# A change to a kernel

A Trainium2 kernel in raw Bass. Each change is traced through the code before it is run; then its result is given, and at the end why.

## The inputs

From the reference program:

~~~python
D_MODEL = 1024
BATCH = 1
SEQ = 512
DEPTH = 1
HEAD_DIM = 64
N_BRANCHES = 4
BRANCH_WIDTH = D_MODEL // 4
A_HEADS = BRANCH_WIDTH // HEAD_DIM
A_PATTERNS = ((128, 1), (512, 4), (2048, 16))
A_BLOCK = 128
B_HEADS = BRANCH_WIDTH // HEAD_DIM
B_LATENT = D_MODEL // 16
IDX_HEADS = 8
IDX_DIM = 32
TOPK_MAX = 256
TOPK_DIV = 4
Q_BLOCK = 128
C_HEADS = 4
C_KEY_DIM = 32
C_VAL_DIM = BRANCH_WIDTH // C_HEADS
C_GATE_RANK = 16
C_GATE_TAU = 16.0
C_CHUNK = 64
D_HEADS = 4
D_HEAD_SIZE = BRANCH_WIDTH // D_HEADS
D_DECAY_RANK = 16
D_ICLR_RANK = 16
D_GATE_RANK = 32
D_GN_EPS = 64e-5
D_IN_WIDTH = 3 * BRANCH_WIDTH + D_DECAY_RANK + D_ICLR_RANK + D_GATE_RANK
RPB_BUCKETS = 32
RPB_MAX_DIST = 2048
RPB_HEADS = A_HEADS + B_HEADS
MOE_GROUPS = 4
MOE_PER_GROUP = 8
MOE_EXPERTS = MOE_GROUPS * MOE_PER_GROUP
MOE_TOPK = 2
MOE_HIDDEN = 256
DN_ALPHA = (2 * DEPTH) ** 0.25
DN_BETA = (8 * DEPTH) ** -0.25
LN_EPS = 1e-5
IN_WIDTH = sum(w for _, w in IN_SPLITS)
DEPTH_2 = 2
GRID_W = 64
def setup_inputs(seed=0):
    out = dict(first_inputs(seed))
    for name, value in second_inputs(seed + 1).items():
        if name != "x":
            out[name + "_2"] = value
    return out
def setup_inputs(seed=0):
    import zlib
    import numpy as np
    out = dict(_drawn_inputs(seed))
    spreads = {}
    factors = {'b_kv_gain': 3.473,
     'c_norm_gain': 3.212,
     'd_w2': 3.517,
     'd_a0': 3.596,
     'd_k_k': 8.0,
     'd_k_a': 3.297,
     'd_gn_w': 4.162,
     'd_gn_b': 8.0,
     'router_g_bias': 6.278,
     'router_e_bias': 6.493,
     'norm_mem_g_2': 8.0,
     'ret_norm_g_2': 6.73,
     'pool_scale_2': 4.256,
     'na_q_norm_g_2': 8.0,
     'na_k_norm_g_2': 8.0,
     'na_rpb_2': 56.615,
     'mem_q_norm_g_2': 8.0,
     'mem_k_norm_g_2': 8.0,
     'norm_ffn_g_2': 2.965}
    for name, (base, spread) in spreads.items():
        noise = np.random.default_rng([zlib.crc32(name.encode()), seed]).standard_normal(out[name].shape)
        drawn = base * np.exp(spread * noise) if base else spread * noise
        out[name] = __import__('jax').numpy.asarray(drawn.astype(out[name].dtype))
    for name, factor in factors.items():
        out[name] = (out[name] * factor).astype(out[name].dtype)
    return out
~~~

## The kernel

This version passes the check below. Parts that the changes do not touch are left out, as marked.

~~~python
import math
from contextlib import ExitStack, contextmanager
import numpy as np
import concourse.bass as bass
from concourse import mybir
F32 = mybir.dt.float32
F32R = mybir.dt.float32r
ALU = mybir.AluOpType
ACT = mybir.ActivationFunctionType
AX = mybir.AxisListType
SEQ, D, FF, LAYERS, EXPERTS = 512, 1024, 2816, 2, 32
KT = D // 128
# ... lines 13 to 29 left out
LATE_GATES = (1, 4, 7)
EARLY = [u for u in range(4 * KT) if u % 8 not in LATE_GATES]
# ... lines 32 to 62 left out
        self.hi = self.lo = None
        self.zero = ctx.enter_context(nc.sbuf_tensor("w_zero", [128, 1], F32))
        self.loaded = [ctx.enter_context(nc.semaphore(f"w_loaded{s}")) for s in range(SLOTS)]
        self.rounded = ctx.enter_context(nc.semaphore("w_rounded"))
# ... lines 67 to 69 left out
        self.n_loaded = 0
# ... lines 71 to 75 left out
    def plan(self, n_blocks):
        self.want = self.blocks + n_blocks
        started = -(-self.want // 16)
        self.to_split = started + 1
        self.to_load = started + 3
        if self.limit is not None:
            self.to_split, self.to_load = min(self.to_split, self.limit), min(self.to_load, self.limit)
    def load(self, sp, upto=None):
        for c in range(self.n_loaded, self.to_load if upto is None else upto):
            if c >= SLOTS:
                sp.wait_ge(self.split, self.turn + (c - SLOTS + 1))
            sp.dma_start(self.raw[:, c % SLOTS, :], self.dram[self.turn + (self.skipped + c), :, :]).then_inc(
                self.loaded[c % SLOTS], 16)
        self.n_loaded = max(self.n_loaded, self.to_load)
# ... lines 90 to 107 left out
    def subtract(self, engine, upto=None):
# ... lines 109 to 128 left out
    def product(self, pe, out, moving, start, stop):
        hi, lo = self.take(pe)
        self.released(pe.matmul(out, hi, moving[0], start=start, stop=False))
        pe.matmul(out, hi, moving[1], start=False, stop=False)
        return pe.matmul(out, lo, moving[0], start=False, stop=stop)
    def product_tm(self, pe, outs, still, n, start, stop):
        hi, lo = self.take(pe, n)
        for out, (sh, sl) in zip(outs, still):
            self.released(pe.matmul(out, sh, hi, start=start, stop=False))
            pe.matmul(out, sh, lo, start=False, stop=False)
            last = pe.matmul(out, sl, hi, start=False, stop=stop)
        return last
# ... lines 141 to 144 left out
class EarlyGates:
    def __init__(self, k, nc, ctx, first_chunk, tiles, banks, out):
        self.k, self.first, self.tiles, self.banks, self.out = k, first_chunk, tiles, banks, out
        self.loaded = [ctx.enter_context(nc.semaphore(f"gate_w_loaded{s}")) for s in range(2)]
        self.x_in = ctx.enter_context(nc.semaphore("gate_x_in"))
        self.made = ctx.enter_context(nc.semaphore("gate_made"))
# ... lines 151 to 153 left out
    def load(self, sp, chunk):
        sp.dma_start(self.k.ws.raw[:, chunk % 2, :], self.k.ws.dram[self.first + chunk, :, :]).then_inc(
            self.loaded[chunk % 2], 16)
# ... lines 157 to 176 left out
    def copy(self, act, n):
        for j in range(self.n_copied, self.n_copied + n):
            act.wait_ge(self.made, j + 1)
            if j >= 2:
                act.wait_ge(self.stored[j % 2], 16 * (j // 2))
            act.activation(self.rows[:, j % 2, :], self.k.bank[self.banks[j]][:, :], ACT.Copy).then_inc(self.copied, 1)
        self.n_copied += n
    def move(self, sp, n):
        for j in range(self.n_stored, self.n_stored + n):
            sp.wait_ge(self.copied, j + 1)
            sp.dma_start(self.out[j, :, :], self.rows[:, j % 2, :]).then_inc(self.stored[j % 2], 16)
            if j % 2 and j // 2 + 2 < self.tiles // 2:
                self.load(sp, j // 2 + 2)
        self.n_stored += n
# ... lines 191 to 203 left out
        sems = [ctx.enter_context(nc.semaphore(n)) for n in names]
# ... lines 205 to 220 left out
def const(k, name, rows=slice(0, 128)):
    return k.consts[rows, CONST[name]:CONST[name] + _widths[name]]
# ... lines 223 to 239 left out
    def tensor(pe, t, zeroed, consts_in, x_in, rounded_x, split_x):
        pe.wait_ge(split_x, t + 1)
# ... lines 242 to 253 left out
    return names, dict(scalar=scalar, gpsimd=gpsimd, tensor=tensor, vector=vector)
def project(k, tiles, out, token_major, moving=None, n_moving=SEQ, first=None, aside=None):
    ws = k.ws
# ... lines 257 to 274 left out
        def _(act):
            if "scalar" in first_run:
                first_run["scalar"](act, *first_sems)
            if "scalar" in aside_run:
                aside_run["scalar"](act, *aside_sems)
# ... lines 280 to 318 left out
        def _(pool):
            if "gpsimd" in first_run:
                first_run["gpsimd"](pool, *first_sems)
            ws.divide(pool)
# ... lines 323 to 326 left out
def norm_programs(k, src, gain, bias, eps, mean, buffers, hi=None, lo=None, out=None, n=SEQ, loads=()):
    ones = const(k, "ones")
    sq, y, rstd, mu, cent = buffers
# ... lines 330 to 346 left out
    def tensor(pe, t, summed, mean_ready, centred, squared, square_used, log_ready, rstd_ready, scaled,
               rounded, tile_done, order, loads_in):
        pe.wait_ge(tile_done, t + 1)
# ... lines 350 to 360 left out
        act.activation(rstd, rstd, ACT.Exp, scale=-0.5).then_inc(rstd_ready, 1)
# ... lines 362 to 400 left out
    return names, dict(sync=sync, tensor_start=tensor_start, tensor=tensor, scalar=scalar, vector=vector)
# ... lines 402 to 411 left out
    def tensor(pe, t, scaled, rounded, tile_done, loads_in):
        pe.wait_ge(tile_done, t + 1)
    def gpsimd(pool, scaled, rounded, tile_done, loads_in):
        pool.wait_ge(tile_done, KT)
    def scalar(act, scaled, rounded, tile_done, loads_in):
        for t in range(KT):
            act.wait_ge(scaled, t + 1)
            act.activation(k.xh[:, t, :], buffer[:, t % 3, :], ACT.Identity, scale=gain(t)).then_inc(rounded, 1)
# ... lines 420 to 431 left out
    return names, dict(sync=sync, sync_end=sync_end, tensor_start=tensor_start, tensor=tensor, scalar=scalar,
                       vector=vector, gpsimd=gpsimd)
GATES_AHEAD = 3
def merge_order(early):
    late = [u for u in range(4 * KT) if u not in early]
    out = [("gate", u) for u in late[:GATES_AHEAD]]
    for u in range(4 * KT):
        out.append(("branch", u))
        if u in late and late.index(u) + GATES_AHEAD < len(late):
            out.append(("gate", late[late.index(u) + GATES_AHEAD]))
    return out
def merge(k, scale_residual, x_dram=None, early=(), early_dram=None, eps=None):
    ws = k.ws
# ... lines 445 to 456 stand in the diff
                    sp.dma_start(k.res[:, :, :], x_dram).then_inc(x_in, 16)
                ws.load(sp)
                if x_dram is not None:
                    sp.wait_ge(x_in, 16)
            @block.tensor
            def _(pe):
                for what, u in merge_order(early):
# ... lines 464 to 471 left out
                    else:
                        n = u % 4
                        if u < 4:
                            pe.wait_ge(branch_split, 2 * n + 2)
                        else:
                            pe.wait_ge(banks_free, u - 3)
                        for c in range(2):
# ... lines 479 to 484 stand in the diff
                    act.dma_start(ahead[:, e % 4, :], early_dram[e, :, :]).then_inc(ahead_in[e % 4], 16)
                for e in range(min(4, len(early))):
# ... lines 487 to 492 left out
                for u in range(4 * KT):
                    if u in early:
# ... lines 495 to 497 left out
                        if e >= 1 and e + 3 < len(early):
                            act.wait_ge(banks_free, early[e - 1] + 1)
                            ahead_load(e + 3)
                        continue
                    l = late.index(u)
                    act.wait_ge(gate_ready, l + 1)
# ... lines 504 to 509 stand in the diff
                if early:
                    ws.subtract(dve, first + 1)
                for t in range(KT):
                    dve.wait_ge(rounded, t + 1)
                    dve.tensor_tensor(yl[:, t, :], k.yb[:, t, :], yh[:, t, :].bitcast(F32), ALU.subtract).then_inc(
                        branch_split, 1)
                for dt in range(KT):
                    for n in range(4):
# ... lines 518 to 520 left out
                        dve.wait_ge(branch_ready, u + 1)
                        dve.tensor_tensor(part[:, 0 if n == 0 else 1, :], gate, k.bank[4 + u % 4][:, :],
                                          ALU.mult).then_inc(banks_free, 1)
                        dve.wait_ge(banks_free, u + 1)
                        if n == 3:
# ... lines 526 to 594 stand in the diff
               and a["pair"] == b["pair"] == s // 4 for s, (a, b) in enumerate(zip(units[0::2], units[1::2])))
    last_of_strip = {u["strip"]: i for i, u in enumerate(units)}
    with memory(k, att_p=(6, SEQ), att_s=(6, 4)) as (prob, small), \
            stage(k, "scores_ready", "biased", "exp_ready", "probs_ready", "turned", "turned_copied", "unit_done",
# ... lines 599 to 608 left out
        def _(sp):
            for s, (dst, src) in enumerate(strip_loads):
                if s >= 4:
                    sp.wait_ge(biased, last_of_strip[s - 4] + 1)
                sp.dma_start(dst, src).then_inc(strip_in[s % 4], 16)
# ... lines 614 to 620 stand in the diff
                if s < steps:
# ... lines 622 to 644 left out
                if w >= 0:
# ... lines 646 to 651 left out
                    for j in range(nj):
                        for i in (2 * w, 2 * w + 1):
                            u = units[i]
# ... lines 655 to 661 stand in the diff
            if kept:
                act.preload_act_table_set("natural_log_exp_and_others")
                for p in range(2):
                    act.activation(kept["work"][:, p, :], kept["rows"][p], ACT.Square).then_inc(kept_squared, 1)
            for s in range(steps + 4):
# ... lines 667 to 673 left out
                if s < steps:
                    for i in (2 * s, 2 * s + 1):
                        u = units[i]
                        act.wait_ge(biased, i + 1)
                        act.activation(prob[:, i % 6, 0:u["n"]], prob[:, i % 6, 0:u["n"]], ACT.Exp,
                                       bias=small[:, i % 6, 0:1], accum_out=small[:, i % 6, 1:2]).then_inc(exp_ready, 1)
# ... lines 680 to 686 left out
                w = s - 4
# ... lines 688 to 694 stand in the diff
            step = Order(dve, order)
            for s in range(steps + 1):
# ... lines 697 to 700 left out
                    step(dve.tensor_tensor(y, y, kept["work"][:, p, :], ALU.mult))
# ... lines 702 to 713 left out
                            step(dve.tensor_scalar(p, b, u["scale"], None, ALU.mult))
                        else:
                            step(dve.scalar_tensor_tensor(p, b, u["scale"], u["bias"], ALU.mult, ALU.add))
# ... lines 717 to 739 left out
    def tensor(pe, rows_in, bias_ready, bias_copied, bias_stored):
        pe.wait_ge(rows_in, 32)
        for j in range(2):
            pe.matmul(k.bank[2 + j][0:8, :], tab[0:34, :], rows[0:34, 512 * j:512 * j + 512], start=True,
                      stop=True).then_inc(bias_ready, 1)
    def vector(dve, rows_in, bias_ready, bias_copied, bias_stored):
        for j in range(2):
            dve.wait_ge(bias_ready, j + 1)
            dve.tensor_copy(out[0:8, 512 * j:512 * j + 512], k.bank[2 + j][0:8, :]).then_inc(bias_copied, 1)
    return names, dict(loads=loads, scalar=scalar, tensor=tensor, vector=vector)
def head_norm(k, jobs, gates=None):
    blk = const(k, "blk64")
# ... lines 752 to 756 left out
        def _(pe):
            for i, n in enumerate(width):
                pe.wait_ge(squared, i + 1)
                pe.matmul(k.bank[i][:, 0:n], blk, sq[:, i % 2, 0:n], start=True, stop=True).then_inc(summed, 1)
            if gates:
                gates.fill(pe, 8)
        @block.sync
        def _(sp):
            if gates:
                gates.move(sp, 1)
# ... lines 767 to 782 left out
        def _(dve):
            step = Order(dve, order)
            for i, n in enumerate(width):
                dve.wait_ge(rstd_ready, i + 1)
                jobs[i]["finish"](dve, step, r[:, i, 0:n]).then_inc(finished, 1)
                dve.wait_ge(finished, i + 1)
# ... lines 789 to 796 left out
        def _(pe):
            for i, (_, srcs) in enumerate(jobs):
                if i >= 2:
                    pe.wait_ge(turned_copied, i - 1)
                for j, s in enumerate(srcs):
                    last = pe.transpose(k.bank[i % 2][:, 128 * j:128 * j + 128], s, const(k, "ident"))
                last.then_inc(turned, 1)
        @block.vector
        def _(dve):
            for i, (out, srcs) in enumerate(jobs):
                dve.wait_ge(turned, i + 1)
                dve.tensor_copy(out, k.bank[i % 2][:, 0:128 * len(srcs)]).then_inc(turned_copied, 1)
def select_keys(k, pj, lowt, select):
    heads, keep = 8, 128
    with memory(k, ix_rel=(4, SEQ), ix_score=(3, SEQ), ix_top=(3, 8)) as (rel, score, top), \
# ... lines 812 to 815 left out
        def _(pe):
            for u, (i, h) in enumerate(units):
                if u >= 4:
                    pe.wait_ge(rel_ready, u - 3)
                rows = slice(32 * (h % 4), 32 * (h % 4) + 32)
# ... lines 821 to 831 stand in the diff
                act.wait_ge(score_ready, u + 1)
                if u >= 4:
                    act.wait_ge(rel_used, u - 3)
# ... lines 835 to 841 stand in the diff
                n = 128 * i + 128
# ... lines 843 to 873 left out
    yb = k.yb
# ... lines 875 to 908 left out
        def _(pe):
            for i, (_, lhs, rhs, _) in enumerate(jobs):
                if i >= 2:
                    pe.wait_ge(product_copied, i - 1)
                pe.matmul(k.bank[i % 2][:, 0:rhs.shape[-1]], lhs, rhs, start=True, stop=True).then_inc(
                    product_ready, 1)
# ... lines 915 to 933 left out
            def _(pe):
                pe.matmul(k.bank[0][:, :], k.mats1[96:112, 0:128], pj[96:112, T1["low"], :], start=True,
                          stop=True).then_inc(gate_ready, 1)
                k.gates.fill(pe, 16)
            @block.sync
            def _(sp):
                k.gates.move(sp, 2)
# ... lines 941 to 981 left out
            def _(act):
                for p in range(2):
                    g = pj[:, T1["cg"] + p, :]
                    act.activation(g, g, ACT.Silu).then_inc(silu_ready, 1)
# ... lines 986 to 1039 left out
def mixer_d(k, pj, av, cv):
# ... lines 1041 to 1054 left out
    with memory(k, tl=(SEQ,), zs=(2, 4)) as (tl, zs):
        with stage(k, "vector_order") as (block, order):
            @block.tensor
            def _(pe):
                k.gates.fill(pe, 16)
            @block.scalar
            def _(act):
                k.gates.copy(act, 2)
            @block.sync
            def _(sp):
                k.gates.move(sp, 2)
# ... lines 1066 to 1095 left out
            def _(sp):
                k.gates.move(sp, 2)
# ... lines 1098 to 1112 left out
        with stage(k, "squared", "summed", "norm_ready", "exponent_ready", "exps_ready", "exps_used",
# ... lines 1114 to 1125 left out
            def _(sp):
                k.gates.move(sp, 3)
                k.gates.end(sp)
            @block.scalar
            def _(act):
                for p in range(2):
                    act.activation((tl[:, :], sh)[p], kk[p], ACT.Square).then_inc(squared, 1)
# ... lines 1133 to 1138 stand in the diff
                    act.activation(e_up, cw[p], ACT.Exp, scale=-1.0).then_inc(exps_ready, 1)
# ... lines 1140 to 1146 stand in the diff
                dve.wait_ge(summed, 2)
                for p in range(2):
# ... lines 1149 to 1187 left out
            def _(pe):
                for p in range(2):
                    pe.matmul(k.bank[p][:, :], const(k, "blk64"), y[p], start=True, stop=True).then_inc(
                        mean_ready, 1)
            @block.vector
            def _(dve):
                step = Order(dve, order)
                for p in range(2):
                    dve.wait_ge(mean_ready, p + 1)
                    step(dve.scalar_tensor_tensor(y[p], k.bank[p][:, :], -1.0 / 64, y[p], ALU.mult, ALU.add))
# ... lines 1198 to 1209 left out
    rows = [slice(64 * (h % 2), 64 * (h % 2) + 64) for h in range(4)]
# ... lines 1211 to 1217 left out
    before = lambda c, n: SETS * (c // 2) + n
# ... lines 1219 to 1231 left out
        def _(sp):
            k.ws.to_load = k.ws.n_loaded + SLOTS
            k.ws.load(sp)
# ... lines 1235 to 1397 left out
    ws = k.ws
# ... lines 1399 to 1401 left out
    ws.skipped, ws.limit = EARLY_CHUNKS + EXPERTS * MOE_CHUNKS, None
    ws.plan(0)
    ws.to_load = c0 + SLOTS
    ident, ones, up, numbers = const(k, "ident"), const(k, "ones"), const(k, "up"), const(k, "count")
    route_bias = k.mats1[:, 512:548]
    four = lambda name: const(k, name).rearrange("p (q e) -> p q e", q=4)
    norm_names = norm_programs(k, k.res, gain1, bias1, k.eps[:, 0:1], True, (None,) * 5, out=k.res)[0]
# ... lines 1409 to 1445 left out
        silu, mid, hid = small[0:2], small[2:4], small[4:6]
# ... lines 1447 to 1703 left out
            dve.wait_ge(norm_sems[norm_names.index("tile_done")], KT)
# ... lines 1705 to 1839 left out
def prepare(k, i, par, eps, pj, rv, nv, mk, mv, work, lgam, bias_dram):
    ws = k.ws
# ... lines 1842 to 1844 left out
    heads = [(pj[:, T2[n] + p, :], par(g)) for n, g in (("nq", "naq"), ("nk", "nak"), ("mq", "memq")) for p in range(2)]
# ... lines 1846 to 1848 left out
    sq, r = k.yb[:, 0:2, :], k.yb[:, 2:4, :]
    cos, sin, turned = (k.yb[:, j, :] for j in (4, 5, 6))
    mem_sum, mem_rstd = k.yb[:, 7, 0:256], k.yb[:, 7, 256:512]
    key_sq = [k.yb[:, 0, 256 * p:256 * p + 256] for p in range(2)]
    key_r = [k.yb[:, 1, 256 * p:256 * p + 256] for p in range(2)]
    rotate, blk, ones = const(k, "rotate"), const(k, "blk64"), const(k, "ones")
# ... lines 1855 to 1857 left out
    with memory(k, made=(2, 512), tab=(60,), region=(4 * n_pad,), memh=("r", KT, 256),
# ... lines 1859 to 1862 left out
        sums = region[:, 2 * n_pad:4 * n_pad].rearrange("p (a n) -> p a n", n=n_pad)
        norm_names, norm = scale_programs(k, lambda t: par("mix", t), scaled)
        with stage(k, "mats_in", "mem_in", "tables_in", "strips_in", "share_in", "tab_in", "sel_in0", "sel_in1",
# ... lines 1866 to 1895 left out
            def _(pool):
                norm["gpsimd"](pool, *norm_sems)
                ws.subtract(pool)
            @block.tensor
            def _(pe):
                def head_sum(t):
                    pe.wait_ge(head_squared, t + 1)
                    if t >= 2:
                        pe.wait_ge(head_log, t - 1)
                    pe.matmul(k.bank[4 + t % 2][:, :], blk, sq[:, t % 2, :], start=True, stop=True).then_inc(
                        head_summed, 1)
# ... lines 1907 to 1920 left out
                for j in range(T2_TILES):
                    if j >= 4:
                        pe.wait_ge(product_copied, j - 3)
                    for t in range(KT):
                        if j == 0:
                            norm["tensor"](pe, t, *norm_sems)
                        last = ws.product(pe, k.bank[j % 4][:, :], (k.xh[:, t, :], k.xl[:, t, :]), t == 0, t == KT - 1)
                    last.then_inc(product_ready, 1)
# ... lines 1929 to 1942 stand in the diff
                        pe.wait_ge(bias_copied, 8)
# ... lines 1944 to 1971 stand in the diff
                norm["scalar"](act, *norm_sems)
                ws.round(act, chunk0 + 1)
                act.wait_ge(mem_in, 16)
                act.wait_ge(norm_sems[norm_names.index("tile_done")], KT)
# ... lines 1976 to 2024 left out
                for p in range(2):
                    act.wait_ge(keys_copied, p + 1)
                    act.activation(key_sq[p], mk[:, p, :], ACT.Square).then_inc(key_squared, 1)
# ... lines 2028 to 2034 stand in the diff
                    act.activation(key_r[p], key_r[p], ACT.Exp, scale=-0.5).then_inc(key_rstd, 1)
# ... lines 2036 to 2038 left out
            def _(dve):
# ... lines 2040 to 2082 left out
                for j in range(T2_TILES):
# ... lines 2084 to 2116 left out
                    if j == 13:
                        dve.wait_ge(strips_in, 16)
                        dve.wait_ge(pool_ready, 2)
                        for h in range(4):
                            decay(h)
# ... lines 2122 to 2141 stand in the diff
    return [flat(k.yb[:, 4:6, :]), flat(k.yb[:, 6:8, :]), flat(pj[:, pv:pv + 2, :]), strips[:, STRIP:2 * STRIP]]
def retention(k, pj, rv, decays, loads):
    with memory(k, wsc=(2, 4, SEQ)) as wsc:
        with stage(k, "scores_ready", "scores_used", "out_ready", "out_copied", "silu_done", "loads_in") as (
                block, scores_ready, scores_used, out_ready, out_copied, silu_done, loads_in):
            @block.sync
            def _(sp):
                for dst, src in loads:
                    sp.dma_start(dst, src).then_inc(loads_in, 16)
                sp.wait_ge(loads_in, 16 * len(loads))
            @block.scalar
            def _(act):
                for p in range(2):
                    g = pj[:, T2["rg"] + p, :]
                    act.activation(g, g, ACT.Silu).then_inc(silu_done, 1)
# ... lines 2157 to 2200 left out
def layer(k, i, bias_dram):
    par = lambda n, j=0: k.par2[:, P2[n] + j:P2[n] + j + 1]
    eps = k.eps[:, 1:2]
    with memory(k, yb=(KT, SEQ)) as k.yb:
        with memory(k, pj2=(T2_TILES, SEQ), rv=(4, 256), nv=(4, 256), mk=(2, 256), mv=(2, 256)) as (
                pj, rv, nv, mk, mv):
            with memory(k, work=(2048,), lgam=(3, 8)) as (work, lgam):
                prepare(k, i, par, eps, pj, rv, nv, mk, mv, work, lgam, bias_dram)
                with memory(k, na_bias=(4, 16, 64)) as bias:
# ... lines 2210 to 2219 left out
                    for q, h in order:
                        rows = slice(64 * (h % 2), 64 * (h % 2) + 64)
                        cols = slice(128 * q, 128 * q + 128)
                        units.append(dict(q=pj[rows, T2["mq"] + h // 2, cols], keys=mk[rows, h // 2, :], n=256,
                                          scale=0.125, bias=None, select=None, strip=None, rows=rows, cols=cols,
# ... lines 2225 to 2229 left out
        merge(k, 1.0, eps=eps)
    feed_forward(k, lambda t: par("ffn", t), eps, k.dram["params2"][i + 1, :, :])
def feed_forward(k, gain, eps, next_params):
    ws = k.ws
# ... lines 2234 to 2246 stand in the diff
                ws.divide(pool)
            @block.tensor
            def _(pe):
                norm["tensor_start"](pe, *norm_sems)
                for j in range(nf):
                    if j >= 2:
                        pe.wait_ge(pair_read, j - 1)
                    for m, done in ((0, act_ready), (1, lin_ready)):
                        for t in range(KT):
                            if j == 0 and m == 0:
                                norm["tensor"](pe, t, *norm_sems)
# ... lines 2258 to 2269 stand in the diff
                step = Order(dve, order)
                for j in range(nf):
                    dve.wait_ge(silu_ready, j + 1)
                    dve.wait_ge(lin_ready, j + 1)
                    dve.tensor_tensor(mid[:, 0, :], silu[:, j % 2, :], k.bank[2 * (j % 2) + 1][:, :],
# ... lines 2275 to 2282 stand in the diff
    with stage(k, "spare0", "spare1", "spare2", "spare3", "spare4", "spare5", "stored") as (block, _, _, _, _, _, _, stored):
        @block.sync
        def _(sp):
            sp.dma_start(k.dram["outT"], k.res[:, :, :]).then_inc(stored, 16)
            sp.wait_ge(stored, 16)
            for c in (end + 1, end + 2):
                sp.wait_ge(ws.loaded[c % SLOTS], 16 * (c // SLOTS + 1))
def build(nc, dram):
    with ExitStack() as ctx:
        k = Kernel(nc, dram)
        k.bank = [ctx.enter_context(nc.psum_tensor(f"bank{b}", [128, 512], F32)) for b in range(8)]
        k.ws = Stream(nc, ctx, dram["weights"])
        k.xh, k.xl, k.res, k.consts, k.par1, k.par2, k.mats1, k.mats2, k.eps = ctx.enter_context(memory(
            k, xh=("r", KT, SEQ), xl=("r", KT, SEQ), res=(KT, SEQ), consts=(CONSTS,), par1=(P1_COLS,),
            par2=(P2_COLS,), mats1=(548,), mats2=(256,), eps=(5,)))
        k.bias_once = nc.dram_tensor("distance_bias_once", (8, 1024), F32, kind="Internal").ap()
        bias_dram = nc.dram_tensor("distance_bias", (8, 128, 1024), F32, kind="Internal").ap()
        k.rows_dram = nc.dram_tensor("token_rows", (SEQ, D), F32, kind="Internal").ap()
        k.picked_dram = nc.dram_tensor("picked_rows", (2 * SEQ, D), F32, kind="Internal").ap()
        grid_dram = nc.dram_tensor("grid_bias", (60, 4096), F32, kind="Internal").ap()
# ... lines 2303 to 2309 stand in the diff
            with memory(k, pj=(T1_TILES, SEQ), av=(4, 256), cv=(4, 256)) as (pj, av, cv):
                with halves_of_weights(k), memory(k, rows=(1024,), tab=(8,), bias_rows=(1024,)) as (
                        rows, tab, bias_rows):
                    project(k, T1_TILES, pj, [(av, 256), (cv, 256)], first=split_start(k),
# ... lines 2314 to 2325 left out
        par = lambda n, j: k.par1[:, P1[n] + j:P1[n] + j + 1]
# ... lines 2327 to 2450 left out
        lo = min(max(qc - 8, 0), 48)
# ... lines 2452 to 2489 left out
    bias = np.concatenate([v["router_g_bias"][0], v["router_e_bias"][0]])
# ... lines 2491 to 2524 left out
~~~

## The check

Each version is built for the chip and then run in the instruction-level simulator with its race detector on. The run must end, and the outputs must be finite and agree with the reference within bounds. A version can fail by a data race, a semaphore race, a deadlock, NaN or inf, wrong values, a read of memory that it has not written, or a refusal by the build. The simulator fills memory that was never written with NaN and refuses most reads of bytes that still belong to an earlier tile.

## Change 1, to the kernel above

~~~diff
--- before.py
+++ after.py
@@ -445,12 +445,16 @@
     late = [u for u in range(4 * KT) if u not in early]
     with memory(k, yh=("r", KT, SEQ), yl=("r", KT, SEQ), mh=("r", KT, SEQ), ml=("r", KT, SEQ), sig=(2, SEQ),
                 part=(2, SEQ), ahead=(4 if early else 1, SEQ)) as (yh, yl, mh, ml, sig, part, ahead):
-        ws.plan(KT * len(late) + 8 * KT)
+        ws.plan(KT * len(late) + 8 * KT + KT * KT)
         first = ws.n_split
+        product_names, product = product_programs(k, KT, mh, ml, scale_residual, eps, part,
+                                                  [(len(late) + i) % 4 for i in range(3)])
         with stage(k, "gate_ready", "sigmoid_ready", "branch_ready", "banks_free", "branch_rounded", "merge_order",
-                   "branch_split", "x_in", "ahead_in0", "ahead_in1", "ahead_in2", "ahead_in3") as (
-                block, gate_ready, sigmoid_ready, branch_ready, banks_free, rounded, order, branch_split, x_in,
-                *ahead_in):
+                   "branch_split", "merged", "x_in", "ahead_in0", "ahead_in1", "ahead_in2", "ahead_in3",
+                   *product_names) as (
+                block, gate_ready, sigmoid_ready, branch_ready, banks_free, rounded, order, branch_split, merged, x_in,
+                ahead_in0, ahead_in1, ahead_in2, ahead_in3, *product_sems):
+            ahead_in = (ahead_in0, ahead_in1, ahead_in2, ahead_in3)
             @block.sync
             def _(sp):
                 if x_dram is not None:
@@ -479,6 +483,8 @@
                             last = ws.product(pe, k.bank[4 + u % 4][:, :], (yh[:, 2 * n + c, :], yl[:, 2 * n + c, :]),
                                               c == 0, c == 1)
                         last.then_inc(branch_ready, 1)
+                product["tensor"](pe, lambda t: pe.wait_ge(merged, t + 1),
+                                  lambda i: pe.wait_ge(sigmoid_ready, late[len(late) - 4 + i] + 1), *product_sems)
             @block.scalar
             def _(act):
                 def ahead_load(e):
@@ -504,6 +510,7 @@
                     if l >= 2:
                         act.wait_ge(banks_free, late[l - 2] + 1)
                     act.activation(sig[:, l % 2, :], k.bank[l % 4][:, :], ACT.Sigmoid).then_inc(sigmoid_ready, 1)
+                product["scalar"](act, *product_sems)
             @block.vector
             def _(dve):
                 step = Order(dve, order)
@@ -526,69 +533,81 @@
                             step(dve.tensor_tensor(mh[:, dt, :], part[:, 0, :], part[:, 1, :], ALU.add))
                         if n:
                             step(dve.tensor_tensor(part[:, 0, :], part[:, 0, :], part[:, 1, :], ALU.add))
-                    step(dve.tensor_tensor(ml[:, dt, :], part[:, 0, :], mh[:, dt, :].bitcast(F32), ALU.subtract))
+                    dve.tensor_tensor(ml[:, dt, :], part[:, 0, :], mh[:, dt, :].bitcast(F32), ALU.subtract).then_inc(
+                        merged, 1)
+                    dve.wait_ge(merged, dt + 1)
+                if x_dram is not None:
+                    dve.wait_ge(x_in, 16)
+                product["vector"](dve, *product_sems)
             @block.gpsimd
             def _(pool):
                 pool.wait_ge(branch_split, KT)
                 if early:
                     ws.subtract(pool, first + 2)
                 ws.divide(pool)
-        add_product(k, KT, mh, ml, scale_residual, eps, part)
-def add_product(k, tiles_in, hi, lo, scale_residual, eps=None, sq=None, params=None):
+def product_programs(k, tiles_in, hi, lo, scale_residual, eps, sq, banks):
+    names = ("product_ready", "product_added", "squared", "square_used", "summed", "log_ready", "rstd_ready")
     ws = k.ws
-    ws.plan(KT * tiles_in)
-    with stage(k, "product_ready", "product_added", "squared", "square_used", "summed", "log_ready",
-               "rstd_ready", "params_in") as (block, product_ready, product_added, squared, square_used, summed,
-                                              log_ready, rstd_ready, params_in):
-        @block.sync
-        def _(sp):
-            if params is not None:
-                sp.dma_start(k.par2[:, :], params).then_inc(params_in, 16)
-            ws.load(sp)
-            if params is not None:
-                sp.wait_ge(params_in, 16)
-        @block.gpsimd
-        def _(pool):
-            ws.divide(pool)
-        @block.tensor
-        def _(pe):
-            for dt in range(KT):
-                if dt >= 2:
-                    pe.wait_ge(product_added, dt - 1)
-                for t in range(tiles_in):
-                    last = ws.product(pe, k.bank[dt % 2][:, :], (hi[:, t, :], lo[:, t, :]), t == 0,
-                                      t == tiles_in - 1)
-                last.then_inc(product_ready, 1)
-            if eps is not None:
-                pe.wait_ge(square_used, KT - 2)
-                pe.matmul(k.bank[2][:, :], const(k, "ones"), sq[:, 0, :], start=True, stop=False)
-                pe.wait_ge(squared, KT)
-                pe.matmul(k.bank[2][:, :], const(k, "ones"), sq[:, 1, :], start=False, stop=True).then_inc(summed, 1)
-        @block.scalar
-        def _(act):
-            if eps is None:
-                return
-            act.preload_act_table_set("natural_log_exp_and_others")
-            for t in range(KT):
-                act.wait_ge(product_added, t + 1)
-                if t >= 2:
-                    act.wait_ge(square_used, t - 1)
-                act.activation(sq[:, min(t, 1), :], k.res[:, t, :], ACT.Square).then_inc(squared, 1)
-            act.wait_ge(summed, 1)
-            act.activation(k.rstd, k.bank[2][:, :], ACT.Ln, scale=1.0 / D, bias=eps).then_inc(log_ready, 1)
-            act.wait_ge(log_ready, 1)
-            act.activation(k.rstd, k.rstd, ACT.Exp, scale=-0.5).then_inc(rstd_ready, 1)
-        @block.vector
-        def _(dve):
-            for dt in range(KT):
-                dve.wait_ge(product_ready, dt + 1)
-                dve.scalar_tensor_tensor(k.res[:, dt, :], k.res[:, dt, :], scale_residual, k.bank[dt % 2][:, :],
-                                         ALU.mult, ALU.add).then_inc(product_added, 1)
-                if eps is not None and dt >= 2:
-                    dve.wait_ge(squared, dt)
-                    if dt >= 3:
-                        dve.wait_ge(square_used, dt - 2)
-                    dve.tensor_tensor(sq[:, 0, :], sq[:, 0, :], sq[:, 1, :], ALU.add).then_inc(square_used, 1)
+    bank, sum_bank = [k.bank[b] for b in banks[0:2]], k.bank[banks[2]]
+    def tensor(pe, wait_tile, wait_bank, product_ready, product_added, squared, square_used, summed, log_ready,
+               rstd_ready):
+        for dt in range(KT):
+            if dt >= 2:
+                pe.wait_ge(product_added, dt - 1)
+            else:
+                wait_bank(dt)
+            for t in range(tiles_in):
+                if dt == 0:
+                    wait_tile(t)
+                last = ws.product(pe, bank[dt % 2][:, :], (hi[:, t, :], lo[:, t, :]), t == 0, t == tiles_in - 1)
+            last.then_inc(product_ready, 1)
+        wait_bank(2)
+        pe.wait_ge(square_used, KT - 2)
+        pe.matmul(sum_bank[:, :], const(k, "ones"), sq[:, 0, :], start=True, stop=False)
+        pe.wait_ge(squared, KT)
+        pe.matmul(sum_bank[:, :], const(k, "ones"), sq[:, 1, :], start=False, stop=True).then_inc(summed, 1)
+    def scalar(act, product_ready, product_added, squared, square_used, summed, log_ready, rstd_ready):
+        act.preload_act_table_set("natural_log_exp_and_others")
+        for t in range(KT):
+            act.wait_ge(product_added, t + 1)
+            if t >= 2:
+                act.wait_ge(square_used, t - 1)
+            act.activation(sq[:, min(t, 1), :], k.res[:, t, :], ACT.Square).then_inc(squared, 1)
+        act.wait_ge(summed, 1)
+        act.activation(k.rstd, sum_bank[:, :], ACT.Ln, scale=1.0 / D, bias=eps).then_inc(log_ready, 1)
+        act.wait_ge(log_ready, 1)
+        act.activation(k.rstd, k.rstd, ACT.Exp, scale=-0.5).then_inc(rstd_ready, 1)
+    def vector(dve, product_ready, product_added, squared, square_used, summed, log_ready, rstd_ready):
+        for dt in range(KT):
+            dve.wait_ge(product_ready, dt + 1)
+            dve.scalar_tensor_tensor(k.res[:, dt, :], k.res[:, dt, :], scale_residual, bank[dt % 2][:, :],
+                                     ALU.mult, ALU.add).then_inc(product_added, 1)
+            if dt >= 2:
+                dve.wait_ge(squared, dt)
+                if dt >= 3:
+                    dve.wait_ge(square_used, dt - 2)
+                dve.tensor_tensor(sq[:, 0, :], sq[:, 0, :], sq[:, 1, :], ALU.add).then_inc(square_used, 1)
+    def plain_scalar(act, *_):
+        pass
+    def plain_tensor(pe, wait_tile, wait_bank, product_ready, product_added):
+        for dt in range(KT):
+            if dt >= 2:
+                pe.wait_ge(product_added, dt - 1)
+            else:
+                wait_bank(dt)
+            for t in range(tiles_in):
+                if dt == 0:
+                    wait_tile(t)
+                last = ws.product(pe, bank[dt % 2][:, :], (hi[:, t, :], lo[:, t, :]), t == 0, t == tiles_in - 1)
+            last.then_inc(product_ready, 1)
+    def plain_vector(dve, product_ready, product_added):
+        for dt in range(KT):
+            dve.wait_ge(product_ready, dt + 1)
+            dve.scalar_tensor_tensor(k.res[:, dt, :], k.res[:, dt, :], scale_residual, bank[dt % 2][:, :],
+                                     ALU.mult, ALU.add).then_inc(product_added, 1)
+    if eps is None:
+        return names[0:2], dict(tensor=plain_tensor, scalar=plain_scalar, vector=plain_vector)
+    return names, dict(tensor=tensor, scalar=scalar, vector=vector)
 def attention(k, units, outs, probt, strip_loads=(), gates=None, kept=None):
     steps = len(units) // 2
     assert all(a["rows"] == slice(0, 64) and b["rows"] == slice(64, 128) and a["cols"] == b["cols"] and a["n"] == b["n"]
@@ -614,7 +633,7 @@
                 if gates and s in (5, 7):
                     gates.move(sp, 1)
             if gates:
-                gates.move(sp, 2)
+                gates.move(sp, 1)
         @block.tensor
         def _(pe):
             for s in range(steps + 3):
@@ -655,7 +674,7 @@
                             last = pe.matmul(out_bank(w // 4)[u["rows"], u["cols"]], u["values"][j],
                                              probt[:, i % 4, 128 * j:128 * j + 128], start=j == 0, stop=j == nj - 1)
                     last.then_inc(unit_done, 1)
-                if gates and s < steps:
+                if gates and s < 12:
                     gates.fill(pe, (3, 3, 2, 0)[s % 4])
         @block.scalar
         def _(act):
@@ -688,7 +707,7 @@
                 if w >= 0 and w % 4 == 3:
                     act.wait_ge(unit_done, w + 1)
                     act.activation(outs[w // 4], out_bank(w // 4)[:, :], ACT.Copy).then_inc(out_copied, 1)
-                if gates and s < steps and s % 4 == 3:
+                if gates and s in (3, 7, 11):
                     gates.copy(act, 1)
         @block.vector
         def _(dve):
@@ -821,11 +840,11 @@
                 pe.matmul(k.bank[u % 4][:, 0:128 * i + 128],
                           pj[rows, T1["iq"] + h // 4, 128 * i:128 * i + 128],
                           pj[rows, T1["ik"], 0:128 * i + 128], start=True, stop=True).then_inc(score_ready, 1)
-            k.gates.fill(pe, 48)
+            k.gates.fill(pe, 56)
         @block.sync
         def _(sp):
             k.gates.begin(sp)
-            k.gates.move(sp, 6)
+            k.gates.move(sp, 7)
         @block.scalar
         def _(act):
             for u, (i, h) in enumerate(units):
@@ -835,7 +854,7 @@
                 n = 128 * i + 128
                 act.activation(rel[:, u % 4, 0:n], k.bank[u % 4][:, 0:n], ACT.Relu, scale=32 ** -0.5).then_inc(
                     rel_ready, 1)
-            k.gates.copy(act, 6)
+            k.gates.copy(act, 7)
         @block.vector
         def _(dve):
             for u, (i, h) in enumerate(units):
@@ -1133,6 +1152,7 @@
                 for p in range(2):
                     act.wait_ge(summed, p + 1)
                     act.activation((tl[:, :], sh)[p], k.bank[p][:, :], ACT.Sqrt).then_inc(norm_ready, 1)
+                k.gates.copy(act, 1)
                 for p in range(2):
                     act.wait_ge(exponent_ready, 3 * p + 3)
                     act.activation(e_dn, cw[p], ACT.Exp).then_inc(exps_ready, 1)
@@ -1140,7 +1160,7 @@
                     act.activation(e_a, lg[p], ACT.Exp).then_inc(exps_ready, 1)
                     act.activation(zs[:, p, :], zs[:, p, :], ACT.Exp).then_inc(exps_ready, 1)
                     act.wait_ge(exps_used, p + 1)
-                k.gates.copy(act, 3)
+                k.gates.copy(act, 2)
             @block.vector
             def _(dve):
                 step = Order(dve, order)
@@ -1929,14 +1949,16 @@
                     if j == 1:
                         pe.wait_ge(mem_reduced, 1)
                         pe.matmul(k.bank[7][:, 0:256], ones, mem_sum, start=True, stop=True).then_inc(mem_summed, 1)
-                    if 1 <= j <= len(heads):
+                    if j == 2:
+                        head_sum(0)
+                    if 2 <= j <= len(heads):
                         head_sum(j - 1)
                     if first_turn < j <= last_turn + 1:
                         rotation(j - 1)
                     if 2 <= j < 10:
                         bias_rows(j - 2)
                 for m in range(2):
-                    if m == 0:
+                    if m:
                         pe.wait_ge(product_copied, T2_TILES)
                     else:
                         pe.wait_ge(rotated_read, 4)
@@ -1944,28 +1966,30 @@
                         pe.wait_ge(mem_log, 1)
                     for t in range(KT):
                         still = [(k.xh[:, t, 128 * q:128 * q + 128], k.xl[:, t, 128 * q:128 * q + 128]) for q in range(4)]
-                        last = ws.product_tm(pe, [k.bank[4 * m + q][:, 0:256] for q in range(4)], still, 2, t == 0,
+                        last = ws.product_tm(pe, [k.bank[4 - 4 * m + q][:, 0:256] for q in range(4)], still, 2, t == 0,
                                              t == KT - 1)
                     last.then_inc(rows_ready, 1)
                 pe.wait_ge(mem_split, KT)
                 pe.wait_ge(rows_copied, 1)
                 for p in range(2):
                     for t in range(KT):
-                        last = ws.product(pe, k.bank[p][:, 0:256], (memh[:, t, :], meml[:, t, :]), t == 0, t == KT - 1)
+                        last = ws.product(pe, k.bank[4 + p][:, 0:256], (memh[:, t, :], meml[:, t, :]), t == 0, t == KT - 1)
                     last.then_inc(keys_ready, 1)
                 for t in range(KT):
+                    if t == 5:
+                        pe.wait_ge(rows_copied, 2)
+                        pe.wait_ge(mats_in, 16)
+                        for p in range(2):
+                            pe.wait_ge(pool_ready, p + 1)
+                            pe.matmul(k.bank[2 + p][:, :], k.mats2[:, 128 * p:128 * p + 128], sums[:, p, 0:SEQ],
+                                      start=True, stop=True).then_inc(pool_product, 1)
+                        for p in range(2):
+                            pe.wait_ge(key_squared, p + 1)
+                            pe.matmul(k.bank[p][:, 0:256], blk, key_sq[p], start=True, stop=True).then_inc(
+                                key_summed, 1)
                     still = [(memh[:, t, 128 * q:128 * q + 128], meml[:, t, 128 * q:128 * q + 128]) for q in range(2)]
-                    last = ws.product_tm(pe, [k.bank[2 + q][:, 0:256] for q in range(2)], still, 2, t == 0, t == KT - 1)
+                    last = ws.product_tm(pe, [k.bank[6 + q][:, 0:256] for q in range(2)], still, 2, t == 0, t == KT - 1)
                 last.then_inc(values_ready, 1)
-                pe.wait_ge(rows_copied, 2)
-                pe.wait_ge(mats_in, 16)
-                for p in range(2):
-                    pe.wait_ge(key_squared, p + 1)
-                    pe.matmul(k.bank[4 + p][:, 0:256], blk, key_sq[p], start=True, stop=True).then_inc(key_summed, 1)
-                for p in range(2):
-                    pe.wait_ge(pool_ready, p + 1)
-                    pe.matmul(k.bank[6 + p][:, :], k.mats2[:, 128 * p:128 * p + 128], sums[:, p, 0:SEQ], start=True,
-                              stop=True).then_inc(pool_product, 1)
             @block.scalar
             def _(act):
                 act.preload_act_table_set("natural_log_exp_and_others")
@@ -2028,7 +2052,7 @@
                 ws.round(act, chunk0 + 11)
                 for p in range(2):
                     act.wait_ge(key_summed, p + 1)
-                    act.activation(key_r[p], k.bank[4 + p][:, 0:256], ACT.Ln, scale=1.0 / 64, bias=eps).then_inc(
+                    act.activation(key_r[p], k.bank[p][:, 0:256], ACT.Ln, scale=1.0 / 64, bias=eps).then_inc(
                         key_log, 1)
                 for p in range(2):
                     act.wait_ge(key_log, p + 1)
@@ -2122,20 +2146,20 @@
                 for m, rows in enumerate((rv, nv)):
                     dve.wait_ge(rows_ready, m + 1)
                     for q in range(4):
-                        last = dve.tensor_copy(rows[:, q, :], k.bank[4 * m + q][:, 0:256])
+                        last = dve.tensor_copy(rows[:, q, :], k.bank[4 - 4 * m + q][:, 0:256])
                     last.then_inc(rows_copied, 1)
                 for p in range(2):
                     dve.wait_ge(keys_ready, p + 1)
-                    dve.tensor_copy(mk[:, p, :], k.bank[p][:, 0:256]).then_inc(keys_copied, 1)
-                dve.wait_ge(values_ready, 1)
-                for q in range(2):
-                    dve.tensor_copy(mv[:, q, :], k.bank[2 + q][:, 0:256])
+                    dve.tensor_copy(mk[:, p, :], k.bank[4 + p][:, 0:256]).then_inc(keys_copied, 1)
+                for p in range(2):
+                    dve.wait_ge(pool_product, p + 1)
+                    dve.tensor_scalar(k.yb[:, 2 + p, :], k.bank[2 + p][:, :], par("pool", p), None, ALU.mult)
                 for p in range(2):
                     dve.wait_ge(key_rstd, p + 1)
                     step(dve.scalar_tensor_tensor(mk[:, p, :], mk[:, p, :], par("memk"), key_r[p], ALU.mult, ALU.mult))
-                for p in range(2):
-                    dve.wait_ge(pool_product, p + 1)
-                    dve.tensor_scalar(k.yb[:, 2 + p, :], k.bank[6 + p][:, :], par("pool", p), None, ALU.mult)
+                dve.wait_ge(values_ready, 1)
+                for q in range(2):
+                    dve.tensor_copy(mv[:, q, :], k.bank[6 + q][:, 0:256])
 def decay_strips(k, pj, strips):
     flat = lambda t: t.rearrange("p a n -> p (a n)")[:, 0:STRIP]
     pv = T2["pv"]
@@ -2234,13 +2258,19 @@
     nf = FF // 128
     with memory(k, fh=("r", nf, SEQ), fl=("r", nf, SEQ), work=(3, SEQ)) as (fh, fl, work):
         silu, mid = work[:, 0:2, :], work[:, 2:3, :]
-        ws.plan(nf * 16)
+        ws.plan(nf * 16 + KT * nf)
+        product_names, product = product_programs(k, nf, fh, fl, 1.0, eps, work[:, 0:2, :], (4, 5, 6))
         norm_names, norm = scale_programs(k, gain, work[:, :, :])
-        with stage(k, "act_ready", "lin_ready", "silu_ready", "pair_read", "vector_order", *norm_names) as (
-                block, act_ready, lin_ready, silu_ready, pair_read, order, *norm_sems):
+        with stage(k, "act_ready", "lin_ready", "silu_ready", "pair_read", "halved", "vector_order", "params_in", *norm_names,
+                   *product_names) as (
+                block, act_ready, lin_ready, silu_ready, pair_read, halved, order, params_in, *sems):
+            norm_sems, product_sems = sems[:len(norm_names)], sems[len(norm_names):]
             @block.sync
             def _(sp):
                 ws.load(sp)
+                sp.wait_ge(norm_sems[norm_names.index("tile_done")], KT)
+                sp.dma_start(k.par2[:, :], next_params).then_inc(params_in, 16)
+                sp.wait_ge(params_in, 16)
             @block.gpsimd
             def _(pool):
                 norm["gpsimd"](pool, *norm_sems)
@@ -2258,12 +2288,14 @@
                             last = ws.product(pe, k.bank[2 * (j % 2) + m][:, :], (k.xh[:, t, :], k.xl[:, t, :]),
                                               t == 0, t == KT - 1)
                         last.then_inc(done, 1)
+                product["tensor"](pe, lambda t: pe.wait_ge(halved, t + 1), lambda i: None, *product_sems)
             @block.scalar
             def _(act):
                 norm["scalar"](act, *norm_sems)
                 for j in range(nf):
                     act.wait_ge(act_ready, j + 1)
                     act.activation(silu[:, j % 2, :], k.bank[2 * (j % 2)][:, :], ACT.Silu).then_inc(silu_ready, 1)
+                product["scalar"](act, *product_sems)
             @block.vector
             def _(dve):
                 norm["vector"](dve, *norm_sems)
@@ -2275,8 +2307,10 @@
                                       ALU.mult).then_inc(pair_read, 1)
                     dve.wait_ge(pair_read, j + 1)
                     step(dve.tensor_copy(fh[:, j, :], mid[:, 0, :]))
-                    step(dve.tensor_tensor(fl[:, j, :], mid[:, 0, :], fh[:, j, :].bitcast(F32), ALU.subtract))
-        add_product(k, nf, fh, fl, 1.0, eps, work[:, 0:2, :], next_params)
+                    dve.tensor_tensor(fl[:, j, :], mid[:, 0, :], fh[:, j, :].bitcast(F32), ALU.subtract).then_inc(
+                        halved, 1)
+                    dve.wait_ge(halved, j + 1)
+                product["vector"](dve, *product_sems)
 def store_out(k, c0):
     ws = k.ws
     end = c0 + LAYERS * LAYER_CHUNKS
@@ -2303,7 +2337,7 @@
         gate_dram = nc.dram_tensor("early_gates", (len(EARLY), 128, SEQ), F32, kind="Internal").ap()
         gate_sems = ctx.enter_context(ExitStack())
         k.gates = EarlyGates(k, nc, gate_sems, PROJECT_CHUNKS, len(EARLY),
-                             [7 if 6 <= j < 10 else 6 + j % 2 for j in range(len(EARLY))], gate_dram)
+                             [7 if 7 <= j < 10 else 6 + j % 2 for j in range(len(EARLY))], gate_dram)
         k.ws.limit = PROJECT_CHUNKS
         k.rstd = k.mats1[:, 0:SEQ]
         with memory(k, yb=(KT, SEQ)) as k.yb:
~~~

### Trace

1. Hunks in order.
- `merge`: plan grows by `KT * KT`. It gains the semaphore `merged`, the product's semaphores, and product banks `(len(late) + i) % 4`. Product programs are appended on tensor, scalar and vector.
- `add_product` becomes `product_programs`.
- `attention`: three gate tiles instead of four (`s < 12`, copies at 3, 7, 11, last `move` 1).
- `select_keys`: fill 56, move 7, copy 7.
- `mixer_d`: `copy(3)` becomes `copy(1)` plus `copy(2)`.
- `prepare`: `head_sum(0)` moves to j = 2. Row banks swap to `4 - 4 * m + q`, keys use banks 4 and 5, values 6 and 7, pool product 2 and 3, key sums 0 and 1. The last two now run inside the value loop at t = 5.
- `feed_forward`: fused product on banks 4, 5, 6, with `halved` and `params_in`.
- `build`: gate bank 7 for `7 <= j < 10`.

2. Merge, `wait_bank`. `late[len(late) - 4 + i] + 1` with 12 late units (1, 4, 7, 9, 12, 15, 17, 20, 23, 25, 28, 31) gives 24, 26, 29. Can `sigmoid_ready` reach those? The printed late activation increments it only 12 times. The early branch's lines 495-497 are left out. The neighbouring waits `act.wait_ge(banks_free, late[l - 2] + 1)` count in u. `ahead` holds raw gate sums, because `gates.copy` uses `ACT.Copy`, so the early tiles also need a sigmoid between `ahead_in` and the vector's use. A count in u fits that, reaching 32, but the increment is not printed. With no early units, late is 0..31, so the waits are 29, 30, 31 and are exact on the printed lines.

3. Merge banks. Both 12 and 32 are 0 mod 4, so the product uses banks 0, 1 and sum bank 2. Their last gate users are l = L-4, L-3, L-2. Scalar reads them before the awaited sigmoid increment. Branch products use banks 4 to 7. Inside the product, dt = 2 waits `product_added` 1 before bank 0, and dt = 7 waits 6 before bank 1.

4. Merge data. PE at dt = 0 waits `merged` t + 1 for t = 0..7. `mh` is written under `step` before `ml`, which reads it, so the increment after `ml` covers both halves. `part` becomes `sq`. Scalar writes row 0 only after `product_added` 1, and vector issues that after `dve.wait_ge(merged, dt + 1)` at dt = 7, so the last read of `part` is complete. Residual: vector waits `x_in` 16 before touching `k.res`. With eps None, two names are returned and the plain programs take exactly two semaphores.

5. Merge weights. 96 + 64 + 64 = 224 blocks is 14 chunks, and 384 blocks is 24. The old first plan ended on 10 or 20 whole chunks, so the block order is unchanged. `ws.divide(pool)` follows `branch_split` 8, which depends on vector only. Sync's `ws.load` follows `split`, and the x transfer is issued before it. No cycle forms.

6. Feed-forward. Gate pairs use banks 0 to 3 and the product 4, 5, 6, so a wait-free `wait_bank` is sound if the scale norm uses no bank. Its printed tensor part only waits `tile_done`. PE's `halved` wait at t = 21 asks 22, and 22 increments exist. `sq` is `work[:, 0:2]`, the silu rows. The first Square waits `product_added` 1, which vector issues after its last `halved` wait, so silu reads are over. `par2` is overwritten after `tile_done` 8. Are gain reads finished? Scalar's `scale=gain(t)` precedes `rounded`, and PE itself treats `tile_done` as both halves ready. `eps` lives in `k.eps`. Blocks: 352 + 176 = 528, 33 chunks, with the 22-chunk boundary whole. Silu to Ln is handled by the table preload.

7. Gate tiles. Select covers tiles 0 to 6, attention 7, 8, 9. Seven tiles of 8 products is 56. Banks are 6, 7, 6, 7, 6, 7, 6, then 7, 7, 7. Tile 6 in bank 6 is copied and moved before the select block ends. Tile 6 needs chunk 3, loaded by the move of tile 3. Tile 8 needs chunk 4, loaded by the move of tile 5. Tile 10 needs chunk 5, loaded by the move of tile 7 at strip 5. The copy of tile 8 at s = 7 needs `stored[0]` at 64: tiles 0, 2, 4, 6, all moved in select. The copy of tile 9 needs tiles 1, 3, 5, 7, and tile 7 moves at strip 5. The moves at strips 5 and 7 wait for the copies at s = 3 and 7, the same scalar steps as before. Moves 2 + 1 equal copies 3. `fill` itself is left out.

8. `mixer_d`: the early `copy(1)` waits `made`. A cycle would need PE to sit behind `exps_ready` before filling. PE's lines 1114-1125 are left out. The totals stay three.

9. `prepare`, head sums: j = 2 issues 0 and 1, then 2 to 5 at j = 3 to 6. Six in all. `head_sum(0)` now stands behind product 2, whose weights come from the second chunk. If scalar waited `head_summed` 1 before rounding that chunk, PE would hang. Scalar's lines 1976-2024 are left out, so this stays open.

10. Row products. m = 0 writes banks 4 to 7 after `rotated_read` 4, `bias_copied` 8 and `mem_log` 1. It no longer waits for all product copies. Banks 4 and 5 were read by the head Ln, and `head_log` 6 is not awaited directly on the printed lines. PE's last tile waited `product_copied` T2_TILES - 4, at least 10 as j = 13 exists, while the head sums ended at j = 6. Vector's per-tile work on those heads probably lies before that, and the bias copies also come later. m = 1 writes banks 0 to 3 after every product copy. Vector reads the matching `4 - 4 * m + q`.

11. Keys go to banks 4 and 5 and values to 6 and 7, all after `rows_copied` 1, which frees banks 4 to 7. At t = 5 `rows_copied` 2 frees 0 to 3. Pool products take 2 and 3, key sums 0 and 1, all distinct from the open groups in 6 and 7, so the Trainium skill's PSUM page raises no `has_written` conflict there.

12. Does t = 5 deadlock? `pool_ready` 2 is already awaited by vector at j = 13, before its row copies. `key_squared` needs `keys_copied`, which vector reaches without needing values. Scalar squares before `ws.round(act, chunk0 + 11)`. Vector then waits `pool_product`, `key_rstd` and finally `values_ready`, and PE has issued both small products before finishing values. Scalar reads `k.bank[p]`, matching. `mk` is rescaled after `key_rstd`, past scalar's squares. The cycle does not form. `yb` rows 2 and 3 were the heads' `r`, finished by then.

13. Weighing. No printed line yields a fault. The riskiest new access is the t = 5 matmuls into banks 0 to 3, closed by `pe.wait_ge(rows_copied, 2)`. The leftover risk is a hang, from the moved `head_sum(0)`, the early `copy(1)`, or the sigmoid count in unseen lines. A pass is forecast.

Verdict before the run: it passes the check (chance of passing: 75 in 100).

### Result

The version passed the check. It also gave the right result on a Trainium2 chip.

## Why change 1 passed

A near version deadlocked:

~~~text
DeadlockException: Deadlock detected!
simulate(): machine quiescent with 52 timeline(s) still parked — deadlock:
  core 0 I-15020: parked on SemWait { wait: SyncWait { sync_type: semaphore, id: 100, ant_name: Some("w_loaded0"), wait_mode: sem_ge_reg, wait_value: None, wait_reg: Some("Pool_tmp_15017") }, receive_overhead_ns: 8 }
  core 0 I-15479: parked on SemWait { wait: SyncWait { sync_type: semaphore, id: 103, ant_name: Some("w_split"), wait_mode: sem_ge_reg, wait_value: None, wait_reg: Some("PE_tmp_15476") }, receive_overhead_ns: 29 }
~~~

From that version to this one:

~~~diff
--- before.py
+++ after.py
@@ -2268,9 +2268,7 @@
             @block.sync
             def _(sp):
-                first = ws.n_loaded
-                ws.load(sp, first + 1)
+                ws.load(sp)
                 sp.wait_ge(norm_sems[norm_names.index("tile_done")], KT)
                 sp.dma_start(k.par2[:, :], next_params).then_inc(params_in, 16)
-                ws.load(sp)
                 sp.wait_ge(params_in, 16)
             @block.gpsimd
~~~

The place that breaks most easily is the sync queue of `feed_forward`. One plan there, `ws.plan(nf * 16 + KT * nf)`, now covers 528 blocks, or 33 chunks, and `par2` must be replaced in the same stage. One full `ws.load(sp)` issues every planned chunk. The parameter transfer follows, held by `tile_done`.

The deciding rule comes from the code. `load` ends with `self.n_loaded = max(self.n_loaded, self.to_load)`, whatever `upto` was. The near version called `ws.load(sp, first + 1)`, which issued one chunk yet marked all planned chunks as loaded. Its later `ws.load(sp)` ran over `range(self.n_loaded, self.to_load)`, which was empty. The remaining chunks were never issued.

The message fits. A Pool instruction is parked on `w_loaded0`, the load semaphore of slot 0, and a PE instruction on `w_split`, which cannot advance without the loaded chunk. The message does not name the stage, so placing both in this one is likely, because the differing lines are only there. This version removes the partial call, and the simulator run ends. The chip result was also right; the near version on a chip is not run.

The trace in hindsight. The forecast was right, but the trace did not examine what the near version got wrong. Step 5 treated sync's `ws.load` for the merge only. Step 6 counted 33 chunks in `feed_forward` and checked the `par2` overwrite, but did not follow how the load call sets `n_loaded`. One clause is false: step 5 says that `branch_split` 8 depends on vector only, but vector waits `rounded` before each of those increments, so it also depends on the engine that rounds. The conclusion that no cycle forms held in the run. The pass settles the hang doubts of steps 2, 8 and 9: the `sigmoid_ready` count, the early `copy(1)` and the moved `head_sum(0)`. Those steps rested on left-out lines, as did the unseen `fill` in step 7 and the "probably" about vector's head work in step 10. The riskiest access named in step 13 was sound, but was not the one the near run tests.

To carry over. When stages are fused and a stream's load is split or moved around another transfer, check what the load call writes to its own counter: a partial load that records the full target leaves the later call empty and its consumers waiting.
